# A change to a kernel

A Trainium2 kernel in Tile. Each change is traced through the code before it is run; then its result is given, and at the end why.

## The inputs

From the reference program:

~~~python
D_MODEL = 1024
BATCH = 1
SEQ = 512
DEPTH = 1
MEM_LEN = 256
CONV_W = D_MODEL
CONV_K = 3
SB_HEADS = 8
SB_HEAD_DIM = 128
SB_W = SB_HEADS * SB_HEAD_DIM
Q_BLOCK = 128
X_HEADS = 4
X_HEAD_DIM = D_MODEL // X_HEADS
D_FF = 2816
RMS_EPS = 1e-6
PROJ_SIZES = (CONV_W, CONV_W, CONV_W, SB_W, SB_W, SB_W, D_MODEL, D_MODEL)
kernel_name = 'hybrid_conv_stickbreak_macaron_layer'
_drawn_inputs = setup_inputs
def setup_inputs(seed: int = 0) -> dict:
    key = jax.random.key(seed)
    ks = jax.random.split(key, 21)
    f32 = jnp.float32
    def dense(k, shape):
        return jax.random.normal(k, shape, f32) * (shape[0] ** -0.5)
    def gain(k):
        return 1.0 + 0.01 * jax.random.normal(k, (D_MODEL,), f32)
    return {
        'x': jax.random.normal(ks[0], (BATCH, SEQ, D_MODEL), f32),
        'mem': jax.random.normal(ks[1], (BATCH, MEM_LEN, D_MODEL), f32),
        'g_ffn1': gain(ks[2]),
        'w_ffn1_gu': dense(ks[3], (D_MODEL, 2 * D_FF)),
        'w_ffn1_down': dense(ks[4], (D_FF, D_MODEL)),
        'g_mix': gain(ks[5]),
        'w_in': dense(ks[6], (D_MODEL, sum(PROJ_SIZES))),
        'b_gate': 0.01 * jax.random.normal(ks[7], (2 * D_MODEL,), f32),
        'conv_w': jax.random.normal(ks[8], (CONV_K, CONV_W), f32) * (CONV_K ** -0.5),
        'w_conv_out': dense(ks[9], (CONV_W, D_MODEL)),
        'w_attn_out': dense(ks[10], (SB_W, D_MODEL)),
        'w_o': dense(ks[11], (D_MODEL, D_MODEL)),
        'g_cross': gain(ks[12]),
        'g_mem': gain(ks[13]),
        'w_cq': dense(ks[14], (D_MODEL, D_MODEL)),
        'w_ckv': dense(ks[15], (D_MODEL, 2 * D_MODEL)),
        'w_co': dense(ks[16], (D_MODEL, D_MODEL)),
        'g_ffn2': gain(ks[17]),
        'w_ffn2_gu': dense(ks[18], (D_MODEL, 2 * D_FF)),
        'w_ffn2_down': dense(ks[19], (D_FF, D_MODEL)),
        'g_final': gain(ks[20]),
    }
def setup_inputs(seed=0):
    import zlib
    import numpy as np
    out = dict(_drawn_inputs(seed))
    spreads = {}
    factors = {'g_ffn1': 8.0,
     'g_mix': 6.147,
     'b_gate': 33.378,
     'g_cross': 64.0,
     'g_mem': 64.0,
     'g_ffn2': 64.0,
     'g_final': 34.837}
    for name, (base, spread) in spreads.items():
        noise = np.random.default_rng([zlib.crc32(name.encode()), seed]).standard_normal(out[name].shape)
        drawn = base * np.exp(spread * noise) if base else spread * noise
        out[name] = __import__('jax').numpy.asarray(drawn.astype(out[name].dtype))
    for name, factor in factors.items():
        out[name] = (out[name] * factor).astype(out[name].dtype)
    return out
~~~

## The kernel

This version passes the check below. Parts that the changes do not touch are left out, as marked.

~~~python
# ... lines 1 to 4 stand in the diff
from concourse._compat import with_exitstack
from concourse.masks import make_identity
F32 = mybir.dt.float32
F32R = mybir.dt.float32r
I32 = mybir.dt.int32
AF = mybir.ActivationFunctionType
ALU = mybir.AluOpType
AX = mybir.AxisListType
P = 128
S = 512
D = 1024
KC = D // P
M = 256
FF = 2816
FC = FF // P
# ... lines 20 to 53 stand in the diff
    ident = cpool.tile([P, P], F32, name="ident")
    ones = cpool.tile([P, P], F32, name="ones")
    nc.gpsimd.memset(ones, 1.0)
    scratch = spool.tile([P, 1], F32, tag="scratch", name="scratch", bufs=1)
    nc.scalar.activation(scratch, ones[:, :1], AF.Copy)
    warm = zbank()
    for _ in range(8):
# ... lines 61 to 64 left out
    nc.gpsimd.affine_select(out=fence[:, :P], in_=fence[:, :P], pattern=[[1, P]], compare_op=ALU.is_gt,
                            fill=0.0, base=0, channel_multiplier=-1)
    nc.gpsimd.affine_select(out=fence[:, 2 * P:], in_=fence[:, 2 * P:], pattern=[[1, 2 * P]],
                            compare_op=ALU.is_gt, fill=0.0, base=-P, channel_multiplier=-1)
    ceil = cpool.tile([P, S], F32, name="ceil")
    ones_r = cpool.tile([P, P], F32R, name="ones_r")
    nc.vector.tensor_scalar(out=ones_r, in0=ones, scalar1=1.0, scalar2=None, op0=ALU.mult)
# ... lines 72 to 78 stand in the diff
        nc.vector.tensor_scalar(out=negtri, in0=tri, scalar1=-1.0, scalar2=None, op0=ALU.mult)
        nc.vector.tensor_scalar(out=ceil, in0=fence, scalar1=1.0e4, scalar2=-1.0e4, op0=ALU.mult, op1=ALU.add)
    def mul(out_, a, b):
        nc.vector.tensor_tensor(out=out_, in0=a, in1=b, op=ALU.mult)
    def split_hi(hi, src, scale=None):
        if scale is None:
            nc.scalar.activation(hi, src, AF.Copy)
        else:
            nc.scalar.activation(hi, src, AF.Copy, scale=scale)
    def split_lo(lo, src, hi, scale=None):
        if scale is None:
            nc.vector.tensor_tensor(out=lo, in0=src, in1=hi.bitcast(F32), op=ALU.subtract)
        else:
            nc.vector.scalar_tensor_tensor(out=lo, in0=src, scalar=scale, in1=hi.bitcast(F32),
                                           op0=ALU.mult, op1=ALU.subtract)
    def split(src, scale=None):
        hi = act_tile(F32R)
        lo = act_tile(F32R)
        split_hi(hi, src, scale)
        split_lo(lo, src, hi, scale)
        return hi, lo
    def split_narrow(src, scale=None):
        t = act_tile(F32R)
        hi, lo = t[:, :M], t[:, M:]
# ... lines 103 to 105 left out
    def split_some(src, c):
        hi = act_tile(F32R)
        lo = act_tile(F32R)
# ... lines 109 to 111 left out
    def mm3(ps, wh, wl, xh, xl, first, last, **kw):
        nc.tensor.matmul(ps, wh, xh, start=first, stop=False, **kw)
        nc.tensor.matmul(ps, wh, xl, start=False, stop=False, **kw)
        nc.tensor.matmul(ps, wl, xh, start=False, stop=last, **kw)
    prog = []
    def step(fn, block=None, half=0, width=P):
        prog.append((fn, block, half, width))
    def run():
        order = [n for n, s in enumerate(prog) if s[1] is not None]
        blocks = []
        for n in order:
            if not any(b is prog[n][1] for b in blocks):
                blocks.append(prog[n][1])
# ... lines 125 to 131 stand in the diff
            _, block, half, width = prog[n]
            at = next(i for i, b in enumerate(blocks) if b is block)
# ... lines 134 to 141 stand in the diff
            parts[n] = tuple(t[:, :m].rearrange("p (k c) -> p k c", c=width) for t in (hi, lo))
        ready = used = 0
        for n, (fn, block, _, _) in enumerate(prog):
            want = 0 if n == 0 else used + 1 if block is None else used + 1 + AHEAD
            while ready < min(want, len(order)):
                prepare(order[ready])
                ready += 1
            if block is None:
                fn()
# ... lines 151 to 156 stand in the diff
            held.append(fn)
        else:
            fn()
    def hold():
        held.append(None)
    def release():
        fns = held[1:]
        held.clear()
        for fn in fns:
            fn()
    def tile_step(block, half, xs, evac, n=S, k0=0, ktot=KC, box=None):
        box = {} if box is None else box
        def fn(hi, lo):
            nk = hi.shape[1]
            if k0 == 0:
                box["ps"] = bank((P, n))
            ps = box["ps"]
            for k in range(nk):
                mm3(ps, hi[:, k, :], lo[:, k, :], *xs[k0 + k], k0 + k == 0, k0 + k == ktot - 1)
            if k0 + nk == ktot:
                evacuate(lambda: evac(ps))
# ... lines 178 to 184 stand in the diff
                    if q == 0:
                        ps[t] = bank()
                    c = slice(t * P, (t + 1) * P)
                    for k in range(2):
                        kk = 2 * q + k
                        xh, xl = xs[kk]
                        nc.tensor.matmul(ps[t], xh[:, c], hi[:, k, :], start=kk == 0, stop=False)
                        nc.tensor.matmul(ps[t], xh[:, c], lo[:, k, :], start=False, stop=False)
                        nc.tensor.matmul(ps[t], xl[:, c], hi[:, k, :], start=False, stop=kk == KC - 1)
                    if q == 3:
                        evacuate(lambda t=t: evac(t, ps[t]))
            step(fn, blocks[q // 2], q % 2, 512)
    class Norm:
        def __init__(self, n=S):
            self.n, self.acc = n, None
        def square(self, h):
            sq = act_tile()[:, :self.n]
            nc.scalar.activation(sq, h, AF.Square)
            return sq
        def add(self, h):
            sq = self.square(h)
            if self.acc is None:
                self.acc = sq
            else:
                nc.vector.tensor_tensor(out=self.acc, in0=self.acc, in1=sq, op=ALU.add)
        def reduce(self, last=None):
            nt = self.n // P
            ps = zbank()
            parts = [self.acc] if last is None else [self.acc, last]
            for part in parts:
                for t in range(nt):
# ... lines 216 to 223 stand in the diff
            y0 = spool.tile([P, nt], I32, tag="ny0", name=nm("ny0"))
            nc.vector.tensor_scalar(out=y0, in0=yi, scalar1=-1.0, scalar2=float(0x5F3759DF),
                                    op0=ALU.mult, op1=ALU.add)
            y = y0.bitcast(F32)
            for _ in range(3):
                a = spool.tile([P, nt], F32, tag="na", name=nm("na"))
                nc.vector.scalar_tensor_tensor(out=a, in0=y, scalar=-0.5, in1=y, op0=ALU.mult, op1=ALU.mult)
                b = spool.tile([P, nt], F32, tag="nb", name=nm("nb"))
# ... lines 232 to 236 left out
        def diagonal(self):
            self.dg = act_tile(F32R), act_tile(F32R)
            for t in range(self.n // P):
                hi, lo = (d[:, t * P:(t + 1) * P] for d in self.dg)
                y = self.cols[:, t:t + 1]
                nc.vector.tensor_scalar(out=hi, in0=ident, scalar1=y, scalar2=None, op0=ALU.mult)
                nc.vector.scalar_tensor_tensor(out=lo, in0=ident, scalar=y, in1=hi.bitcast(F32),
                                               op0=ALU.mult, op1=ALU.subtract)
        def spread(self, copy=None):
            ps = zbank()[:, :self.n]
            for i, d in enumerate(self.dg):
                nc.tensor.matmul(ps, ones_r, d[:, :self.n], start=i == 0, stop=i == 1)
            self.row = act_tile()[:, :self.n]
            if copy is None:
                nc.vector.tensor_copy(out=self.row, in_=ps)
            else:
                copy(self.row, ps)
        def spread_and_release(self):
# ... lines 255 to 340 stand in the diff
        f = act_tile()
        nc.vector.scalar_tensor_tensor(out=f, in0=ps, scalar=float(P) ** -0.5, in1=rm.row,
                                       op0=ALU.mult, op1=ALU.mult)
        qk["q", hd] = split(f)
    def ev_k(hd, ps):
        f = act_tile()
        mul(f, ps, rm.row)
        qk["k", hd] = split(f)
# ... lines 349 to 365 left out
    def scores(hd):
# ... lines 367 to 376 left out
        nc.scalar.activation(t, t, AF.Exp, scale=-1.0)
# ... lines 378 to 384 left out
        hi, lo = wide_tile(F32R), wide_tile(F32R)
# ... lines 386 to 395 left out
    def sticks(hd):
        z = zs.pop(hd)
        t, sp, after = sps.pop(hd)
        for b in (2, 1, 0):
            if b == 2:
                sums = [(slice(256, S), negtri, sp, slice(1152, WIDE)), (slice(0, 256), negones, sp, slice(1152, WIDE)),
                        (slice(0, 256), negtri, sp, slice(896, 1152))]
            else:
                c = slice((b + 1) * P, S)
                sums = [(c, negones, after[b], c), (spans[b], negtri, sp, regions[b])]
# ... lines 406 to 412 left out
        ah, al = sp
# ... lines 414 to 416 left out
    def gather(hd, late):
        y = bank()
        ah, al = av.pop(hd)
# ... lines 420 to 451 left out
    def ev_gate(m, j, ps, sig=True):
# ... lines 453 to 455 left out
        if sig:
            sigmoid(m, j)
    def sigmoid(m, j):
        nc.scalar.activation(gates[m, j], gates[m, j], AF.Sigmoid, bias=col((B_GC, B_GS)[j], m))
    gate_blocks = [w_gate[m] for m in range(KC)]
    def gate_step(m, j, sig=True):
        tile_step(gate_blocks[m], j, xm, lambda ps: ev_gate(m, j, ps, sig))
# ... lines 463 to 469 stand in the diff
    step(lambda: mul(row2, rm.row, rm.row))
    values(0)
    cb_blocks = [w_cb[i] for i in range(KC // 2)]
    for hd in range(HEADS):
        late = hd < LATE
        step(lambda hd=hd: scores(hd))
        if hd < HEADS - 1:
# ... lines 477 to 483 left out
        step(lambda hd=hd: sticks(hd))
        tile_step(cx, 1, xm, lambda ps, hd=hd: ev_cx(hd, ps))
        tile_step(cb_blocks[hd // 2], hd % 2, xm, lambda ps, late=late: ev_cb(late, ps))
        step(lambda hd=hd, late=late: gather(hd, late))
# ... lines 488 to 506 left out
    for m in range(KC):
        block = w_mix[m]
        tile_step(block, 0, yc, lambda ps, m=m: ev_conv_out(m, ps))
        tile_step(block, 1, ys, lambda ps, m=m: ev_attn_out(m, ps))
    xc, rc = [], Norm()
    def after_mixer(m, ps):
        nc.vector.tensor_tensor(out=h[m], in0=ps, in1=h[m], op=ALU.add)
        xc.append(split(h[m], col(G_CROSS, m)))
# ... lines 515 to 521 stand in the diff
        t = mx.pop()
        for k in range(KC):
            mx.append(split_narrow(t[:, k, :], col(G_MEM, k)))
            rmem.add(t[:, k, :])
    for i in range(KC // 2):
        block = w_o[i]
        for j in range(2):
            tile_step(block, j, mg, lambda ps, m=2 * i + j: after_mixer(m, ps))
# ... lines 530 to 547 left out
    for u in range(XH):
        block = w_ck[u]
# ... lines 550 to 562 left out
    def softmax(hd):
        for two in range(2):
# ... lines 565 to 577 left out
            for i in range(2):
                nc.scalar.activation(e[:, i * M:(i + 1) * M], sc[:, i * M:(i + 1) * M], AF.Exp, bias=nb[:, i:i + 1],
                                     scale=scl["pos"][:, 2 * two + i:2 * two + i + 1], accum_out=sm[:, i:i + 1])
            rec = spool.tile([P, 2], F32, tag="rec", name=nm("rec"))
            nc.vector.reciprocal(out=rec, in_=sm)
            for i in range(2):
                half = e[:, i * M:(i + 1) * M]
                nc.vector.tensor_scalar(out=half, in0=half, scalar1=rec[:, i:i + 1], scalar2=None, op0=ALU.mult)
                es[hd, 2 * two + i] = half
    def turn(hd):
        pt = [bank(), bank()]
        for t in range(4):
            for mc in range(2):
                nc.tensor.transpose(out=pt[mc][:, t * P:(t + 1) * P], in_=es[hd, t][:, mc * P:(mc + 1) * P],
                                    identity=ident)
        pts[hd] = [split(ps) for ps in pt]
# ... lines 594 to 614 left out
    step(lambda: turn(1))
    step(lambda: softmax(2))
    cq_steps(3)
    step(lambda: mix(1))
    step(lambda: turn(2))
    step(lambda: softmax(3))
    cross_values(1)
# ... lines 622 to 713 stand in the diff
    return np.ascontiguousarray(
        w.reshape(k // P, P, n // 256, 2, P).transpose(2, 1, 3, 0, 4).reshape(n // 256, P, -1))
def _paired(a, b):
    import numpy as np
# ... lines 718 to 726 stand in the diff
    return np.ascontiguousarray(w.reshape(2, 4, P, n, 512).transpose(3, 0, 2, 1, 4).reshape(n, 2, P, 2048))
def kernel(**inputs):
    import numpy as np
    import concourse.bacc as bacc
    from concourse.bass_utils import run_bass_kernel_spmd
    i = {k: np.asarray(v) for k, v in inputs.items()}
    cb, cc, cx, q, k, v, gc, gs = (i["w_in"][:, D * n:D * (n + 1)] for n in range(8))
# ... lines 734 to 747 stand in the diff
        "w_cb": _tiles(cb),
        "w_gate": _paired(gc, gs),
        "w_mix": _paired(i["w_conv_out"], i["w_attn_out"]),
        "w_o": _tiles(i["w_o"]),
        "w_ck": _tiles(i["w_ckv"][:, :D]),
# ... lines 753 to 769 stand in the diff
~~~

## The check

Each version is built for the chip and then run in the instruction-level simulator with its race detector on. The run must end, and the outputs must be finite and agree with the reference within bounds. A version can fail by a data race, a semaphore race, a deadlock, NaN or inf, wrong values, a read of memory that it has not written, or a refusal by the build. The simulator fills memory that was never written with NaN and refuses most reads of bytes that still belong to an earlier tile. Tile gives a tile its slot at its first write; tiles of one tag take their slots in the order in which the code first writes them, while other ready work may be reordered; a deadlock over slots is found when the kernel is built.

## Change 1, to the kernel above

~~~diff
--- before.py
+++ after.py
@@ -1,4 +1,4 @@
-from contextlib import ExitStack
+from contextlib import ExitStack, contextmanager
 import concourse.bass as bass
 import concourse.tile as tile
 from concourse import mybir
@@ -20,34 +20,50 @@
 HEADS = 8
 XH = 4
 EPS = 1e-6
-G_FFN1, G_MIX, G_CROSS, G_MEM, G_FFN2, G_FINAL = (8 * i for i in range(6))
-B_GC, B_GS = 48, 56
-CW = 64
-NCONST = 88
-DOWN = ((0, 8), (8, 7), (15, 7))
+G_FFN1, G_MIX, G_CROSS, G_MEM, G_FFN2 = (8 * i for i in range(5))
+B_GC, B_GS = 40, 48
+CW = 56
+NCONST = 80
+BLOCKS = tuple((n, min(512, FF - n)) for n in range(0, FF, 512))
+def _pairs():
+    out = []
+    for n, w in BLOCKS:
+        c, m = n // P, w // P // 2
+        out += [(c + j, c + m + j) for j in range(m)]
+    return out
+PAIRS = _pairs()
+SEGS = ((0, 6), (6, 5))
+PRODUCTS = ((1, "A"), (5, "C"), (6, "A"), (2, "B"), (7, "A"), (4, "A"), (3, "C"))
 WIDE = 1408
 AHEAD = 2
+UNITS_AHEAD, LOADS_AHEAD, WBUFS = 3, 4, 5
 @with_exitstack
-def layer_kernel(ctx, tc, xt, memt, consts, w_gu1, w_dn1, w_qk, w_v, w_cx, w_cb, w_gate,
-                 w_mix, w_o, w_ck, w_cv, w_cq, w_co, w_gu2, w_dn2, out):
+def layer_kernel(ctx, tc, xt, xr, memt, consts, g_final, w_gu1, w_dn1, w_dt1, w_qk, w_v, w_cx, w_cb, w_gate,
+                 w_mix, w_o, w_ck, w_cv, w_cq, w_co, w_gu2, w_dn2, w_dt2, out):
     nc = tc.nc
     cpool = ctx.enter_context(tc.tile_pool(name="cpool", bufs=1))
-    wpool = ctx.enter_context(tc.tile_pool(name="wpool", bufs=3))
-    apool = ctx.enter_context(tc.tile_pool(name="apool", bufs=61))
     spool = ctx.enter_context(tc.tile_pool(name="spool", bufs=4))
-    psum = ctx.enter_context(tc.tile_pool(name="psum", bufs=5, space=bass.MemoryType.PSUM))
+    psum = ctx.enter_context(tc.tile_pool(name="psum", bufs=8, space=bass.MemoryType.PSUM))
+    dram = ctx.enter_context(tc.tile_pool(name="dram", bufs=1, space=bass.MemoryType.DRAM))
+    pools = {}
+    @contextmanager
+    def phase(**bufs):
+        with ExitStack() as s:
+            for name, n in bufs.items():
+                pools[name] = s.enter_context(tc.tile_pool(name=nm(name), bufs=n, reuse_waits="tile"))
+            yield
     names = {}
     def nm(base):
         names[base] = names.get(base, 0) + 1
         return f"{base}{names[base]}"
     def act_tile(dt=F32, shape=(P, S)):
-        return apool.tile(list(shape), dt, tag="A", name=nm("a"))
+        return pools["a"].tile(list(shape), dt, tag="A", name=nm("a"))
     def wide_tile(dt=F32):
-        return apool.tile([P, WIDE], dt, tag="Z", name=nm("w"), bufs=3)
+        return pools["a"].tile([P, WIDE], dt, tag="Z", name=nm("w"), bufs=3)
     def bank(shape=(P, S)):
         return psum.tile(list(shape), F32, tag="ps", name=nm("ps"))
     def zbank():
-        return psum.tile([P, S], F32, tag="z", name=nm("z"), bufs=3)
+        return psum.tile([P, S], F32, tag="ps", name=nm("z"))
     cst = cpool.tile([P, NCONST], F32, name="cst")
     def col(base, i):
         return cst[:, base + i:base + i + 1]
@@ -72,7 +88,7 @@
     negones = cpool.tile([P, P], F32R, name="negones")
     negtri = cpool.tile([P, P], F32R, name="negtri")
     def late_constants():
-        tri = act_tile(F32, (P, P))
+        tri = act_tile()[:, :P]
         nc.gpsimd.affine_select(out=tri, in_=ones, pattern=[[-1, P]], compare_op=ALU.is_ge, fill=0.0,
                                 base=0, channel_multiplier=1)
         nc.vector.tensor_scalar(out=negones, in0=ones, scalar1=-1.0, scalar2=None, op0=ALU.mult)
@@ -125,7 +141,7 @@
         raws, parts = [], {}
         def load():
             block = blocks[len(raws)]
-            raw = wpool.tile([P, 2048], F32, tag="raw", name=nm("raw"), bufs=2)
+            raw = pools["w"].tile([P, 2048], F32, tag="raw", name=nm("raw"), bufs=2)
             nc.sync.dma_start(out=raw[:, :block.shape[-1]], in_=block)
             raws.append(raw)
         def prepare(n):
@@ -134,8 +150,8 @@
             while len(raws) < min(at + 2, len(blocks)):
                 load()
             m = block.shape[-1] // 2
-            hi = wpool.tile([P, 1024], F32R, tag="whi", name=nm("whi"))
-            lo = wpool.tile([P, 1024], F32R, tag="wlo", name=nm("wlo"))
+            hi = pools["w"].tile([P, 1024], F32R, tag="whi", name=nm("whi"))
+            lo = pools["w"].tile([P, 1024], F32R, tag="wlo", name=nm("wlo"))
             src = raws[at][:, half * m:(half + 1) * m]
             split_hi(hi[:, :m], src)
             split_lo(lo[:, :m], src, hi[:, :m])
@@ -151,6 +167,7 @@
             else:
                 fn(*parts.pop(n))
                 used += 1
+        prog.clear()
     held = []
     def evacuate(fn):
         if held:
@@ -178,7 +195,6 @@
         step(fn, block, half)
     def rows_steps(blocks, xs, ntok, evac):
         ps = {}
-        blocks = [blocks[0], blocks[1]]
         for q in range(4):
             def fn(hi, lo, q=q):
                 for t in range(ntok):
@@ -216,8 +232,11 @@
                     nc.tensor.matmul(ps[:, t:t + 1], part[:, t * P:(t + 1) * P], ones[:, 0:1],
                                      start=part is self.acc and t == 0, stop=part is parts[-1],
                                      skip_group_check=True)
+            self.newton(ps[:, :nt])
+        def newton(self, sums):
+            nt = self.n // P
             v = spool.tile([P, nt], F32, tag="nv", name=nm("nv"))
-            nc.vector.tensor_scalar(out=v, in0=ps[:, :nt], scalar1=1.0 / D, scalar2=EPS, op0=ALU.mult, op1=ALU.add)
+            nc.vector.tensor_scalar(out=v, in0=sums, scalar1=1.0 / D, scalar2=EPS, op0=ALU.mult, op1=ALU.add)
             yi = spool.tile([P, nt], I32, tag="nyi", name=nm("nyi"))
             nc.vector.tensor_scalar(out=yi, in0=v.bitcast(I32), scalar1=1, scalar2=None,
                                     op0=ALU.logical_shift_right)
@@ -255,86 +274,270 @@
             self.diagonal()
             self.spread()
             release()
-    def ffn(xs, r, w_gu, w_dn, evac, lead=None, finish=None):
-        a, gate = [], {}
-        def gated(ps):
-            g = act_tile()
-            mul(g, ps, r.row)
-            nc.scalar.activation(g, g, AF.Silu)
-            gate["g"] = g
-        def up(ps):
-            u = act_tile()
-            mul(u, ps, r.row)
-            mul(u, u, gate["g"])
-            if len(a) < 3:
-                w = wide_tile(F32R)
-                hi, lo = w[:, :S], w[:, S:2 * S]
-                split_hi(hi, u)
-                split_lo(lo, u, hi)
-                a.append((hi, lo))
-            else:
-                a.append(split(u))
-        evacs = gated, up
-        n = 0
-        for i in range(FC):
-            block = w_gu[i]
-            if i == 0 and lead is not None:
-                lead(block, evacs)
-                continue
-            for j in range(2):
-                tile_step(block, j, xs, evacs[j])
-                n += 1
-                if n == 1:
-                    step(r.reduce)
-                if n == 2:
-                    step(r.spread_and_release)
-        for i in range(KC // 2):
-            boxes = {}, {}
-            off = 0
-            if finish is not None and i == KC // 2 - 1:
-                finish(w_dn[i], a)
-                break
-            for k0, nk in DOWN:
-                block = w_dn[i][:, off:off + nk * 256]
-                off += nk * 256
-                for j in range(2):
-                    tile_step(block, j, a, lambda ps, m=2 * i + j: evac(m, ps), k0=k0, ktot=FC, box=boxes[j])
+    SIDE = (1, 2, 4, 5, 6, 7, 3)
+    class Weights:
+        def __init__(self, tiles, n):
+            self.src, self.n, self.t = tiles, n, {}
+            self.size = [q[0].shape[-1] for q in tiles]
+        def load(self, q, u):
+            t = pools["w"].tile([P, 1024], F32, tag="raw", name=nm("raw"))[:, :self.size[u]]
+            nc.sync.dma_start(out=t, in_=self.src[u][q])
+            self.t[q, u] = t
+        def loads(self):
+            return [(self, q, u) for q in range(4) for u in range(len(self.src))]
+        NEEDS = {1: (0,), 5: (0, 1), 6: (0, 1, 2), 2: (3,), 7: (1, 2), 4: (3,), 3: (2,)}
+        def make(self, i, u):
+            t = self.t
+            b11, b12, b22 = (t.get((q, u)) for q in range(3))
+            def sum_(out, a, b, op=ALU.subtract):
+                nc.gpsimd.tensor_tensor(out=out, in0=a, in1=b, op=op)
+            if i == 5:
+                t["T1", u] = pools["w"].tile([P, 1024], F32, tag="raw", name=nm("raw"))[:, :self.size[u]]
+                sum_(t["T1", u], b12, b11)
+            elif i == 6:
+                sum_(b12, b22, b12)
+                sum_(b11, b12, b11, ALU.add)
+            elif i == 4:
+                sum_(t[3, u], t[3, u], b11)
+            src = {1: b11, 2: t.get((3, u)), 3: b22, 4: t.get((3, u)), 5: t.get(("T1", u)), 6: b11, 7: b12}[i]
+            hi, lo = (pools["w"].tile([P, 1024], F32R, tag=tag, name=nm(tag), bufs=WBUFS) for tag in ("whi", "wlo"))
+            m = self.size[u]
+            split_hi(hi[:, :m], src)
+            split_lo(lo[:, :m], src, hi[:, :m])
+            return [(hi[:, j:j + self.n], lo[:, j:j + self.n]) for j in range(0, m, self.n)]
+    class Plan:
+        def __init__(self):
+            self.steps, self.units, self.loads = [], [], []
+        def step(self, fn):
+            self.steps.append((fn, None))
+        def block(self, w, side, evac, before=()):
+            self.loads += w.loads()
+            banks = {}
+            def product(place, i, name, units, t):
+                parts = [x for u in units for x in u.parts]
+                if place in (0, 1, 3):
+                    banks[name, t] = bank((P, w.n))
+                ps = banks[name, t]
+                for k, (bh, bl) in enumerate(parts):
+                    ah, al = side(i, k, t)
+                    first, last = k == 0, k == len(parts) - 1
+                    kw = dict(skip_group_check=place not in (0, 1, 3))
+                    nc.tensor.matmul(ps, ah, bh, start=first and place in (0, 1, 3), stop=False, **kw)
+                    nc.tensor.matmul(ps, ah, bl, start=False, stop=False, **kw)
+                    nc.tensor.matmul(ps, al, bh, start=False, stop=last, **kw)
+                evac(i, t, ps)
+            for place, (i, name) in enumerate(PRODUCTS):
+                if place in before:
+                    self.step(before[place])
+                units = [Unit(w, i, u) for u in range(len(w.src))]
+                self.units += units
+                for t in range(2):
+                    self.steps.append((lambda place=place, i=i, name=name, units=units, t=t:
+                                       product(place, i, name, units, t), units))
+        def run(self):
+            made = loaded = 0
+            def load(upto):
+                nonlocal loaded
+                while loaded < min(upto, len(self.loads)):
+                    w, q, u = self.loads[loaded]
+                    w.load(q, u)
+                    loaded += 1
+            place = {id(u): n for n, u in enumerate(self.units)}
+            index = {(id(w), q, u): n for n, (w, q, u) in enumerate(self.loads)}
+            for fn, units in self.steps:
+                if units is not None:
+                    upto = min(place[id(units[-1])] + 1 + UNITS_AHEAD, len(self.units))
+                    while made < upto:
+                        x = self.units[made]
+                        need = max(index[id(x.w), q, x.u] for q in Weights.NEEDS[x.i])
+                        load(need + 1 + LOADS_AHEAD)
+                        x.parts = x.w.make(x.i, x.u)
+                        made += 1
+                fn()
+    class Unit:
+        def __init__(self, w, i, u):
+            self.w, self.i, self.u, self.parts = w, i, u, None
+    def up(g, r, w_gu, before):
+        plan, parts, sums = Plan(), {}, {}
+        hidden = [dram.tile([P, 7, n, 256], F32, name=nm("hidden")) for _, n in SEGS]
+        def half(t):
+            return t.rearrange("p (k c) -> p k c", c=256)
+        def prepare():
+            x = [pools["e"].tile([P, 4, S], F32, tag="E", name=nm("x")) for _ in range(2)]
+            a11, a21, a12, a22 = (x[k][:, :, s:s + 256] for k in range(2) for s in (0, 256))
+            def put(i, src):
+                hi, lo = (pools["s"].tile([P, 1024], F32R, tag="side", name=nm("s")) for _ in range(2))
+                nc.scalar.activation(half(hi), src, AF.Copy)
+                nc.vector.tensor_tensor(out=half(lo), in0=src, in1=half(hi).bitcast(F32), op=ALU.subtract)
+                parts[i] = hi, lo
+            def sum_(eng, a, b, op):
+                t = half(pools["w"].tile([P, 1024], F32, tag="raw", name=nm("raw")))
+                eng.tensor_tensor(out=t, in0=a, in1=b, op=op)
+                return t
+            for k in range(KC):
+                nc.scalar.activation(x[k // 4][:, k % 4, :], h[k], AF.Copy, scale=col(g, k))
+                if k == 3:
+                    put(1, a11)
+            s1 = sum_(nc.vector, a21, a22, ALU.add)
+            put(5, s1)
+            s2 = sum_(nc.vector, s1, a11, ALU.subtract)
+            put(6, s2)
+            put(2, a12)
+            put(7, sum_(nc.gpsimd, a11, a21, ALU.subtract))
+            put(4, a22)
+            put(3, sum_(nc.gpsimd, a12, s2, ALU.subtract))
+        def side(i, k, t):
+            c = slice(k * 256 + t * P, k * 256 + (t + 1) * P)
+            return tuple(x[:, c] for x in parts[i])
+        def evac_of(b, n):
+            a = {}
+            def small():
+                return act_tile()[:, :n]
+            def rr(t):
+                return r.cols[:, t:t + 1]
+            def fused(out, ps, t):
+                nc.vector.scalar_tensor_tensor(out=out, in0=ps, scalar=rr(t), in1=out, op0=ALU.mult, op1=ALU.add)
+            def evac(i, t, ps):
+                if i == 1:
+                    a["g", t] = small()
+                    nc.scalar.activation(a["g", t], ps, AF.Copy, scale=rr(t))
+                elif i == 6:
+                    a["u", t] = small()
+                    nc.scalar.activation(a["u", t], ps, AF.Copy, scale=rr(t))
+                elif i == 2:
+                    fused(a["g", t], ps, t)
+                    nc.scalar.activation(a["g", t], a["g", t], AF.Silu)
+                elif i == 7:
+                    a["u", t + 2] = small()
+                    nc.scalar.activation(a["u", t + 2], ps, AF.Copy, scale=rr(t + 2))
+                    fused(a["u", t + 2], a["C", t], t + 2)
+                elif i == 5:
+                    a["C", t] = ps
+                elif i == 4:
+                    a["g", t + 2] = small()
+                    nc.scalar.activation(a["g", t + 2], ps, AF.Silu, scale=rr(t + 2))
+                    mul(a["g", t + 2], a["g", t + 2], a.pop(("u", t + 2)))
+                elif i == 3:
+                    fused(a["u", t], ps, t)
+                    mul(a["g", t], a["g", t], a.pop(("u", t)))
+            return a, evac
+        def turn(a, j, m, place):
+            e = pools["e"].tile([P, 8, 256], F32, tag="E", name=nm("e"))
+            for c, (chunk, order) in enumerate(((j, (2, 3, 0, 1)), (j + m, (0, 1, 2, 3)))):
+                ps = bank()
+                for n, t in enumerate(order):
+                    nc.tensor.transpose(out=ps[:, n * P:(n + 1) * P], in_=a["g", t][:, chunk * P:(chunk + 1) * P],
+                                        identity=ident)
+                nc.scalar.activation(e[:, 2 * c:2 * c + 2, :].rearrange("p k c -> p (k c)"), ps, AF.Copy)
+            a21, a11, a12, a22, s1, s2, s3, s4 = (e[:, q, :] for q in range(8))
+            for out_, x, y, op in ((s1, a21, a22, ALU.add), (s2, s1, a11, ALU.subtract),
+                                   (s3, a11, a21, ALU.subtract), (s4, a12, s2, ALU.subtract)):
+                nc.gpsimd.tensor_tensor(out=out_, in0=x, in1=y, op=op)
+            seg = next(n for n, (p, q) in enumerate(SEGS) if p <= place < p + q)
+            nc.sync.dma_start(out=hidden[seg][:, :, place - SEGS[seg][0], :], in_=e[:, 1:, :])
+        place, late, row = 0, None, 0
+        for b, (_, n) in enumerate(BLOCKS):
+            rows = 4 * n // 1024
+            per = 1024 // n
+            units = 4 // per
+            w = Weights([[w_gu[row + q * units + u] for q in range(4)] for u in range(units)], n)
+            row += 4 * units
+            a, evac = evac_of(b, n)
+            turns = {}
+            if late is not None:
+                for slot, job in zip((2, 4), late):
+                    turns[slot] = job
+            if b == 0:
+                plan.step(prepare)
+                plan.step(before)
+            plan.block(w, side, evac, turns)
+            m = n // P // 2
+            late = [lambda a=a, j=j, m=m, p=place + j: turn(a, j, m, p) for j in range(m)]
+            place += m
+        for job in late:
+            plan.step(job)
+        plan.run()
+        return hidden
+    def down(hidden, ht, w_dn, w_dt, before, done):
+        plan, row, tail = Plan(), 0, 0
+        for s, (_, n) in enumerate(SEGS):
+            tiles = [[w_dn[row + q * (n // 2) + u] for q in range(4)] for u in range(n // 2)]
+            row += 4 * (n // 2)
+            if n % 2:
+                tiles.append([w_dt[tail + q] for q in range(4)])
+                tail += 4
+            parts = {}
+            def part(i, s=s, n=n, parts=parts):
+                src = pools["s"].tile([P, n * 256], F32, tag="hid", name=nm("hid"), bufs=3)
+                nc.sync.dma_start(out=src, in_=hidden[s][:, SIDE.index(i)].rearrange("p n c -> p (n c)"))
+                hi, lo = (pools["s"].tile([P, n * 256], F32R, tag=tag, name=nm(tag), bufs=3) for tag in ("shi", "slo"))
+                split_hi(hi, src)
+                split_lo(lo, src, hi)
+                parts[i] = hi, lo
+            def side(i, k, t, parts=parts):
+                c = slice(k * 256 + t * P, k * 256 + (t + 1) * P)
+                return tuple(x[:, c] for x in parts[i])
+            held = {}
+            def evac(i, t, ps, s=s, held=held):
+                def add(tok, half, src):
+                    o = ht[:, tok, half * 512:(half + 1) * 512]
+                    nc.vector.scalar_tensor_tensor(out=o, in0=src, scalar=0.5, in1=o, op0=ALU.mult, op1=ALU.add)
+                if i in (1, 2):
+                    add(t, 0, ps)
+                elif i in (6, 3):
+                    add(t, 1, ps)
+                elif i == 5:
+                    add(t + 2, 1, ps)
+                elif i == 7:
+                    add(t + 2, 1, ps)
+                elif i == 4:
+                    add(t + 2, 0, ps)
+                if s == len(SEGS) - 1:
+                    done(i, t)
+            jobs = {p: (lambda p=p, part=part: part(PRODUCTS[p][0])) for p in range(7)}
+            if s == 0:
+                first = jobs[0]
+                jobs[0] = lambda first=first: (first(), before())
+            plan.block(Weights(tiles, 512), side, evac, jobs)
+        plan.run()
     h_all = cpool.tile([P, KC, S], F32, name="h")
     h = [h_all[:, k, :] for k in range(KC)]
-    x1, r1 = [], Norm()
-    def lead(block, evacs):
-        src = block.rearrange("p (j k c) -> p j k c", j=2, c=P)
-        def fn():
-            hold()
-            raw = wpool.tile([P, 2, KC, P], F32, tag="raw", name=nm("raw"), bufs=2)
-            hi = [wpool.tile([P, KC, P], F32R, tag="whi", name=nm("whi")) for _ in range(2)]
-            lo = [wpool.tile([P, KC, P], F32R, tag="wlo", name=nm("wlo")) for _ in range(2)]
-            ps = [bank(), bank()]
-            for a, b in ((0, 1), (1, 2), (2, 4), (4, 6), (6, 8)):
-                nc.sync.dma_start(out=h_all[:, a:b, :], in_=xt[a:b].rearrange("k p s -> p k s"))
-                if a == 0:
-                    nc.sync.dma_start(out=cst, in_=consts)
-                nc.sync.dma_start(out=raw[:, :, a:b, :], in_=src[:, :, a:b, :])
-            for k in range(KC):
-                x1.append(split(h[k], col(G_FFN1, k)))
-                for j in range(2):
-                    split_hi(hi[j][:, k, :], raw[:, j, k, :])
-                    split_lo(lo[j][:, k, :], raw[:, j, k, :], hi[j][:, k, :])
-                for j in range(2):
-                    mm3(ps[j], hi[j][:, k, :], lo[j][:, k, :], *x1[k], k == 0, k == KC - 1)
-            for j in range(2):
-                evacuate(lambda j=j: evacs[j](ps[j]))
-        step(fn)
-        def squares():
-            for k in range(KC):
-                r1.add(h[k])
-        step(squares)
+    r1 = Norm()
     xm, rm = [], Norm()
-    def after_ffn1(m, ps):
-        nc.vector.scalar_tensor_tensor(out=h[m], in0=ps, scalar=0.5, in1=h[m], op0=ALU.mult, op1=ALU.add)
+    def load_x():
+        for a, b in ((0, 2), (2, 4), (4, 6), (6, 8)):
+            nc.sync.dma_start(out=h_all[:, a:b, :], in_=xt[a:b].rearrange("k p s -> p k s"))
+            if a == 0:
+                nc.sync.dma_start(out=cst, in_=consts)
+    def norm1():
+        for k in range(KC):
+            r1.add(h[k])
+        r1.reduce()
+    with phase(w=14):
+        with phase(s=14, e=3, a=12):
+            load_x()
+            hidden = up(G_FFN1, r1, w_gu1, norm1)
+        with phase(t=1, s=3, a=2):
+            ht = pools["t"].tile([P, S // P, D], F32, name="ht1")
+            nc.sync.dma_start(out=ht, in_=xr.rearrange("t p d -> p t d"))
+            sums = spool.tile([P, 4], F32, name="sums1", bufs=1)
+            def squares(i, t):
+                tok = {3: t, 4: t + 2}.get(i)
+                if tok is not None:
+                    sq = pools["a"].tile([P, D], F32, tag="sq", name=nm("sq"))
+                    nc.scalar.activation(sq, ht[:, tok, :], AF.Square, accum_out=sums[:, tok:tok + 1])
+            down(hidden, ht, w_dn1, w_dt1, lambda: None, squares)
+            rm.newton(sums)
+            turned = {}
+            for m in range(KC):
+                ps = bank()
+                for t in range(4):
+                    nc.tensor.transpose(out=ps[:, t * P:(t + 1) * P], in_=ht[:, t, m * P:(m + 1) * P], identity=ident)
+                nc.scalar.activation(h[m], ps, AF.Copy)
+    mixer_pools = phase(w=3, a=61)
+    mixer_pools.__enter__()
+    for m in range(KC):
         xm.append(split(h[m], col(G_MIX, m)))
-        rm.add(h[m])
-    ffn(x1, r1, w_gu1, w_dn1, after_ffn1, lead)
     row2 = act_tile()
     qk = {}
     def ev_q(hd, ps):
@@ -463,7 +666,6 @@
     LATE = 5
     step(hold)
     q_step(0)
-    step(rm.reduce)
     k_step(0)
     step(rm.spread_and_release)
     step(late_constants)
@@ -515,7 +717,7 @@
         rc.add(h[m])
     mx, rmem = [], Norm(M)
     def load_mem():
-        t = wpool.tile([P, KC, M], F32, tag="raw", name=nm("raw"), bufs=2)
+        t = pools["w"].tile([P, KC, M], F32, tag="raw", name=nm("raw"), bufs=2)
         nc.sync.dma_start(out=t, in_=memt.rearrange("p (k c) -> p k c", c=M))
         mx.append(t)
     def split_mem():
@@ -622,92 +824,48 @@
     step(lambda: turn(3))
     step(lambda: mix(2))
     step(lambda: mix(3))
-    xf, rf = [], Norm()
+    rf = Norm()
     def after_cross(m, ps):
         nc.vector.tensor_tensor(out=h[m], in0=ps, in1=h[m], op=ALU.add)
-        xf.append(split(h[m], col(G_FFN2, m)))
         rf.add(h[m])
     for i in range(KC // 2):
         block = w_co[i]
         for j in range(2):
             tile_step(block, j, os_, lambda ps, m=2 * i + j: after_cross(m, ps))
-    ro = Norm()
-    hg = {}
-    def after_ffn2(m, ps):
-        nc.vector.scalar_tensor_tensor(out=h[m], in0=ps, scalar=0.5, in1=h[m], op0=ALU.mult, op1=ALU.add)
-        ro.add(h[m])
-    def finish(blocks, a):
-        m0 = KC - 2
-        ps, kept = {}, {}
-        cols = slice(0, M), slice(M, S)
-        norms, last = (Norm(M), Norm(M)), {}
-        on_pool = range(KC), (KC - 1,)
-        def sums(j, half, hi, lo, k0, ks=None):
-            if k0 == 0:
-                ps[j, half] = bank((P, M))
-            for k in range(hi.shape[1]) if ks is None else ks:
-                xh, xl = a[k0 + k]
-                mm3(ps[j, half], hi[:, k, :], lo[:, k, :], xh[:, cols[half]], xl[:, cols[half]],
-                    k0 + k == 0, k0 + k == FC - 1)
-        def update(j, half):
-            hs = h[m0 + j][:, cols[half]]
-            nc.vector.scalar_tensor_tensor(out=hs, in0=ps[j, half], scalar=0.5, in1=hs, op0=ALU.mult, op1=ALU.add)
-            norms[half].acc = ro.acc[:, cols[half]]
-            if j == 0:
-                norms[half].add(hs)
-            else:
-                last[half] = norms[half].square(hs)
-        def store(half):
-            for m in range(0, KC, 2):
-                o = act_tile()
-                for i in range(2):
-                    eng = nc.gpsimd if m + i in on_pool[half] else nc.vector
-                    eng.tensor_tensor(out=o[:, i * M:(i + 1) * M], in0=hg[m + i][:, cols[half]],
-                                      in1=norms[half].row, op=ALU.mult)
-                nc.sync.dma_start(out=out[m:m + 2, :, cols[half]].rearrange("k p s -> p k s"),
-                                  in_=o.rearrange("p (k s) -> p k s", s=M))
-        def gain(m, c):
-            nc.scalar.activation(hg[m][:, c], h[m][:, c], AF.Copy, scale=col(G_FINAL, m))
-        def fn(j, k0, hi, lo):
-            if k0 + hi.shape[1] < FC:
-                for half in range(2):
-                    sums(j, half, hi, lo, k0)
-                return
-            sums(j, 0, hi, lo, k0)
-            kept[j] = hi, lo
-            update(j, 0)
-            if j == 0:
-                return
-            for m in range(m0):
-                hg[m] = act_tile()
-                gain(m, slice(0, S))
-            nk = hi.shape[1]
-            sums(0, 1, *kept[0], k0, range(nk // 2))
-            norms[0].reduce(last[0])
-            sums(0, 1, *kept[0], k0, range(nk // 2, nk))
-            norms[0].diagonal()
-            update(0, 1)
-            sums(1, 1, *kept[1], k0, range(nk - 2))
-            norms[0].spread(nc.scalar.copy)
-            sums(1, 1, *kept[1], k0, range(nk - 2, nk))
-            update(1, 1)
-            norms[1].reduce(last[1])
-            for j in range(2):
-                hg[m0 + j] = act_tile()
-                gain(m0 + j, slice(0, S))
-            norms[1].diagonal()
-            store(0)
-            norms[1].spread()
-            store(1)
-        off = 0
-        for k0, nk in DOWN:
-            block = blocks[:, off:off + nk * 256]
-            off += nk * 256
-            for j in range(2):
-                step(lambda hi, lo, j=j, k0=k0: fn(j, k0, hi, lo), block, j)
-    step(hold)
-    ffn(xf, rf, w_gu2, w_dn2, after_ffn2, finish=finish)
     run()
+    rf.reduce()
+    mixer_pools.__exit__(None, None, None)
+    with phase(w=14):
+        with phase(s=14, e=3, a=12):
+            hidden = up(G_FFN2, rf, w_gu2, lambda: None)
+        with phase(t=1, s=3, a=4):
+            ht = pools["t"].tile([P, S // P, D], F32, name="ht2")
+            gain = pools["t"].tile([P, D], F32, name="gain")
+            nc.sync.dma_start(out=gain, in_=g_final.partition_broadcast(P))
+            sums2 = spool.tile([P, 8], F32, name="sums2", bufs=1)
+            ro = Norm()
+            def turn_back():
+                for t in range(4):
+                    for half in range(2):
+                        ps = bank()
+                        for m in range(4):
+                            nc.tensor.transpose(out=ps[:, m * P:(m + 1) * P],
+                                                in_=h[4 * half + m][:, t * P:(t + 1) * P], identity=ident)
+                        nc.scalar.activation(ht[:, t, half * 512:(half + 1) * 512], ps, AF.Copy)
+            def squares2(i, t):
+                for tok, half in {2: ((t, 0),), 7: ((t + 2, 1),), 4: ((t + 2, 0),), 3: ((t, 1),)}.get(i, ()):
+                    sq = pools["a"].tile([P, 512], F32, tag="sq", name=nm("sq"))
+                    nc.scalar.activation(sq, ht[:, tok, half * 512:(half + 1) * 512], AF.Square,
+                                         accum_out=sums2[:, 4 * half + tok:4 * half + tok + 1])
+            down(hidden, ht, w_dn2, w_dt2, turn_back, squares2)
+            both = spool.tile([P, 4], F32, name="both", bufs=1)
+            nc.vector.tensor_tensor(out=both, in0=sums2[:, :4], in1=sums2[:, 4:], op=ALU.add)
+            ro.newton(both)
+            for t in (2, 3, 0, 1):
+                o = pools["a"].tile([P, D], F32, tag="o", name=nm("o"))
+                nc.vector.scalar_tensor_tensor(out=o, in0=ht[:, t, :], scalar=ro.cols[:, t:t + 1], in1=gain,
+                                               op0=ALU.mult, op1=ALU.mult)
+                nc.sync.dma_start(out=out[t], in_=o)
 def _tiles(w):
     import numpy as np
     k, n = w.shape
@@ -718,9 +876,27 @@
     k, n = a.shape
     both = np.stack([w.reshape(k // P, P, n // P, P).transpose(2, 1, 0, 3) for w in (a, b)], axis=2)
     return np.ascontiguousarray(both.reshape(n // P, P, -1))
-def _grouped(w):
+def _quads(w, k1, k2, n1, n2, two):
     import numpy as np
-    return np.ascontiguousarray(np.concatenate([_tiles(w[a * P:(a + n) * P]) for a, n in DOWN], axis=2))
+    out = []
+    for ks, (n, m) in ((k1, n1), (k1, n2), (k2, n2), (k2, n1)):
+        q = np.stack([w[c * P:(c + 1) * P, n:n + m] for c in ks])
+        out.append(q.reshape(len(ks) // two, two, P, m).transpose(0, 2, 1, 3).reshape(-1, P, two * m))
+    return np.concatenate(out)
+def _up(w):
+    import numpy as np
+    k1, k2 = range(KC // 2), range(KC // 2, KC)
+    return np.concatenate([_quads(w, k1, k2, (n, m), (FF + n, m), 1024 // m) for n, m in BLOCKS])
+def _down(w):
+    import numpy as np
+    whole, rest = [], []
+    for a, n in SEGS:
+        k1, k2 = ([p[i] for p in PAIRS[a:a + n]] for i in range(2))
+        even = n // 2 * 2
+        whole.append(_quads(w, k1[:even], k2[:even], (0, 512), (512, 512), 2))
+        if n > even:
+            rest.append(_quads(w, k1[even:], k2[even:], (0, 512), (512, 512), 1))
+    return np.concatenate(whole), np.concatenate(rest)
 def _halves(w):
     import numpy as np
     n = w.shape[1] // 512
@@ -734,14 +910,19 @@
     def chan(a):
         return a.reshape(-1, P).T
     consts = np.concatenate(
-        [chan(i[n]) for n in ("g_ffn1", "g_mix", "g_cross", "g_mem", "g_ffn2", "g_final", "b_gate")]
+        [chan(i[n]) for n in ("g_ffn1", "g_mix", "g_cross", "g_mem", "g_ffn2", "b_gate")]
         + [chan(i["conv_w"])], axis=1)
+    dn1, dt1 = _down(i["w_ffn1_down"])
+    dn2, dt2 = _down(i["w_ffn2_down"])
     arrays = {
         "xt": i["x"][0].T.reshape(KC, P, S),
+        "xr": i["x"][0].reshape(S // P, P, D),
         "memt": i["mem"][0].T.reshape(KC, P, M).transpose(1, 0, 2).reshape(P, KC * M),
         "consts": consts,
-        "w_gu1": _paired(i["w_ffn1_gu"][:, :FF], i["w_ffn1_gu"][:, FF:]),
-        "w_dn1": _grouped(i["w_ffn1_down"]),
+        "g_final": i["g_final"].reshape(1, D),
+        "w_gu1": _up(i["w_ffn1_gu"]),
+        "w_dn1": dn1,
+        "w_dt1": dt1,
         "w_qk": _paired(q, k),
         "w_v": _halves(v),
         "w_cx": _paired(cc, cx),
@@ -753,17 +934,18 @@
         "w_cv": _halves(i["w_ckv"][:, D:]),
         "w_cq": _tiles(i["w_cq"]),
         "w_co": _tiles(i["w_co"]),
-        "w_gu2": _paired(i["w_ffn2_gu"][:, :FF], i["w_ffn2_gu"][:, FF:]),
-        "w_dn2": _grouped(i["w_ffn2_down"]),
+        "w_gu2": _up(i["w_ffn2_gu"]),
+        "w_dn2": dn2,
+        "w_dt2": dt2,
     }
-    nc = bacc.Bacc("TRN2", target_bir_lowering=False, num_devices=1)
+    nc = bacc.Bacc("TRN2", target_bir_lowering=False, num_devices=1, dynamic_dma_scratch_size=1024)
     feed, args = {}, []
     for name, a in arrays.items():
         a = np.ascontiguousarray(a)
         feed[f"in_{name}"] = a
         args.append(nc.dram_tensor(f"in_{name}", a.shape, mybir.dt.from_np(a.dtype), kind="ExternalInput").ap())
-    args.append(nc.dram_tensor("out_t", (KC, P, S), F32, kind="ExternalOutput").ap())
+    args.append(nc.dram_tensor("out_t", (S // P, P, D), F32, kind="ExternalOutput").ap())
     with tile.TileContext(nc) as tc:
         layer_kernel(tc, *args)
     r = run_bass_kernel_spmd(nc, [feed], core_ids=[0])
-    return np.ascontiguousarray(r.results[0]["out_t"].reshape(D, S).T).reshape(1, S, D)
+    return np.ascontiguousarray(r.results[0]["out_t"]).reshape(1, S, D)
~~~

### Trace

1. Inventory in diff order.
 - Constants: G_FINAL leaves, CW becomes 56, NCONST 80; BLOCKS, PAIRS, SEGS, PRODUCTS, WBUFS are new.
 - Pools: wpool/apool become `pools[...]` opened by `phase`; PSUM becomes one tag "ps" with 8 bufs; a DRAM pool is added.
 - `tri` becomes a slice of a full act tile; `run` gains `prog.clear()`; `rows_steps` loses its list copy; `newton` is split out of `reduce`.
 - `ffn` becomes Weights/Plan/Unit/up/down: tags raw, whi, wlo, side, E, A, hid, shi, slo, sq, o.
 - Load, norm, mixer entry and the final norm are rewritten; `out` is now token-major.
 - Host: `_quads`, `_up`, `_down`, xr, g_final, DMA scratch 1024.

2. Constants: consts are five gains (40 columns), b_gate 16 (40 to 55) and conv_w 24 (56 to 79). That gives 80, equal to NCONST, with B_GC 40, B_GS 48 and CW 56 in place.

3. Is the seven-product algebra right? `make`: product 5 uses T1=B12-B11. Product 6 overwrites b12 with B22-B12 (T3) and b11 with T3+B11 (T2). Product 4 makes B21-T2, which is -T4. Bank A gathers P1, +P6, +P7, +P4 with that negative; C gathers P5, +P3; B holds P2. In `up`, C11=P1+P2 (copied at 1, fused at 2). C12=(P1+P6)+(P5+P3), from u[t] at 6 and fused at 3. C22=A at 7 plus C while C is still only P5. C21=A at 4. All four are the Winograd sums. `down` adds the same snapshots with factor 0.5: (1,2) to (t,0), (6,3) to (t,1), (5,7) to (t+2,1), 4 to (t+2,0).

4. In-place weights: product 2 reads t[3] before product 4 alters it, and 7 reads b12 after 6 made T3. Unit order 1,5,6,2,7,4,3 is program order, and Tile tracks each overwrite against earlier readers.

5. Accumulating after a read: places 0, 1, 3 use start=True at k=0 on a fresh bank. Later products use start=False over the same columns, so written-bits are set and they add, as the Trainium skill's PSUM page describes; by that page the hardware allows a synchronised mid-group read. The bank is one Tile tensor, so evacuation and next matmul are ordered. Six banks per block plus two for `turn` make 8.

6. Layouts. `_quads` order (k1,n1),(k1,n2),(k2,n2),(k2,n1) matches q=0..3 as b11, b12, b22, B21. Up, m=512: two=2, two tiles per quadrant; last block m=256: two=4, one tile; both are [P,1024]. Down seg 0: six chunks, three tiles. Seg 1: two plus one tail of 512 columns from w_dt, and `size[u]` handles it. `turn`: chunk j ordered (2,3,0,1) gives a21,a11; chunk j+m gives a12,a22; PAIRS uses the same (c+j, c+m+j). `e[:,1:]` stores a11,a12,a22,s1,s2,s3,s4, exactly SIDE=(1,2,4,5,6,7,3).

7. whi/wlo slots in `down`: 3 units per product, UNITS_AHEAD 3, so 6 tiles against WBUFS 5. Can that lock? At the first product 1u0..1u2 and 5u0..5u1 fill five; 5u2 waits for 1u0's release, after product 1's matmuls. Those need only parts already split and free banks, nothing behind 5u2. Work proceeds on PE, so this is a stall, not a cycle.

8. raw slots in `down`: seg 0 has loads 0..11. Making product 2 (need index 11) calls load(16), so 16 tiles are wanted while seg 0's twelve live on: 14 slots, indices 14 and 15 wait for b12 of 7u0 and 7u1. Those splits need whi slots freed by product 6's matmuls. Product 6's `part(6)` DMA was emitted by the preceding step, ahead of the waiting loads on sync. Units of 7 take no raw tile themselves. The wait ends.
 In `up`: 8 loads + 2 T1 + next loads stays within 14. Act tiles: four old g plus g0,g1,u0,u1, then u2,u3 after the slot-4 turn, under 12.

9. `rows_steps`: without the list, `blocks[q // 2]` on a DRAM access pattern may yield a new object per call, while `run` compares with `is`. Then a block is loaded twice, each copy used with its own half; data are the same, cost only. How values are passed is left out.

10. Space in the up phase, in bytes: raw 14*4096=57344; whi+wlo 40960; side 57344; E 24576; A 24576; sum 204800. Printed cpool: h 16384, cst 320, five [P,P] tiles 2560, ceil 2048: 21312. Together 226112. Limit: 224 KiB is 229376, less scratch 1024 (against the usual 16 KiB on the skill's SBUF page) is about 228,200, leaving about 2,100. Printed spool tags in 32-byte slots come to roughly 900. `fence` (its allocation is left out) could cost 2048 more if it is an F32 tile in cpool; that would overrun. The deciding line is not printed, so this remains the chief risk, not a finding.

11. Down phases: first 98304+16384+55296+8192; second 198656 in all; both smaller. Mixer phase 182784 fits.

12. Reads before writes: `squares` takes tok t at product 3 and t+2 at product 4, each last to touch its row. `squares2` takes halves after 2, 7, 4, 3, likewise final. All 4 and 8 accumulator columns are written before `newton`. Does `turn_back` precede the first add? Yes, it sits in jobs[0], ahead of product 1. `hidden` is a Tile DRAM tile, so its stores order the loads. `rr` columns exist because `before` runs as a step before product 1, and rf.reduce precedes phase two.

13. Operands: gpsimd sums touch SBUF only; `fused` has one PSUM tensor input; matmul width is at most 512. What `g_final.partition_broadcast(P)` gives on a (1,D) pattern no page states.

14. Weighing: no data fault or slot cycle follows from the printed code. The riskiest access is reading banks A and C between accumulations, closed by Tile's tracking on `ps`. The narrow SBUF total is the main way to fail, by refusal of the build. Forecast: it passes.

Verdict before the run: it passes the check (chance of passing: 64 in 100).

### Result

The version was refused by the build.

~~~text
ValueError: Not enough space for pool "a1" with 24 kb per partition, max_allocated=0 in MemoryType.SB. There was 22.46875 kb per partition left
  Pool allocated at kernel.py:53
  line 949, in kernel: layer_kernel(tc, *args)
~~~

## Trying a fix

Step 10 feared this overrun. Pool "a1" is the first up phase's `a=12`: 12 tiles of 2048 bytes are the 24 kb asked for, and 22.46875 kb are left, so 1568 bytes are missing. The extra 2048 bytes are likely `fence`. `ceil` takes another 2048 in cpool but serves only the mixer; moving it there keeps every slot count.

~~~diff
--- before.py
+++ after.py
@@ -83,5 +83,4 @@
     nc.gpsimd.affine_select(out=fence[:, 2 * P:], in_=fence[:, 2 * P:], pattern=[[1, 2 * P]],
                             compare_op=ALU.is_gt, fill=0.0, base=-P, channel_multiplier=-1)
-    ceil = cpool.tile([P, S], F32, name="ceil")
     ones_r = cpool.tile([P, P], F32R, name="ones_r")
     nc.vector.tensor_scalar(out=ones_r, in0=ones, scalar1=1.0, scalar2=None, op0=ALU.mult)
@@ -535,6 +534,7 @@
                     nc.tensor.transpose(out=ps[:, t * P:(t + 1) * P], in_=ht[:, t, m * P:(m + 1) * P], identity=ident)
                 nc.scalar.activation(h[m], ps, AF.Copy)
-    mixer_pools = phase(w=3, a=61)
+    mixer_pools = phase(w=3, a=61, k=1)
     mixer_pools.__enter__()
+    ceil = pools["k"].tile([P, S], F32, name="ceil")
     for m in range(KC):
         xm.append(split(h[m], col(G_MIX, m)))
~~~

Moving `ceil` out frees 2 kb during the up phases: 24.46875 kb against 24, so 0.46875 kb stays free, in the second up phase too. The mixer phase grows from 182784 to 184832 bytes and fits. `late_constants` writes `ceil` inside `run()`, before the mixer pools close. Left-out lines might use it earlier, which is unlikely. The refusal may have hidden a deadlock over the raw slots of `down`, the larger risk. Chance of passing: 73 in 100.

The patched version passed the check.

The run confirms that 2048 bytes out of `cpool` are enough for both up phases, and that the feared deadlock over raw slots does not arise; it was not run on a chip. The patch cures the fault and keeps every buffer count. That `ceil` "serves only the mixer" guessed at left-out lines. `negones` and `negtri`, also written only in `late_constants`, could move likewise.

## Why change 1 failed

The deciding rule is that a pool must fit in the space left per partition beside every pool still open. `cpool` and `spool` are open for the whole kernel, so a constant that waits for the mixer is paid for in both up phases as well.

Before the change nothing came so near: `wpool` and `apool` held 182784 bytes, as the mixer phase did after it. An up phase asks for 204800, which is 22016 more, while the smaller DMA scratch gives back 15360 against the usual 16 KiB.

On a chip. The build refuses this version, so no program exists and nothing reaches a chip.

The trace in hindsight. Step 10 had the right pool total and a limit that is consistent with the message, then stopped at "The deciding line is not printed, so this remains the chief risk, not a finding." The printed code did place `fence`. Its `affine_select` calls run on `nc.gpsimd` before any `phase` is entered, when `pools = {}` is still empty, so `act_tile` could not supply it, and GpSimd cannot use PSUM. `late_constants` reads it in the mixer, so it persists through the first up phase. Its 512 columns show in `pattern=[[1, 2 * P]]` on `fence[:, 2 * P:]`; that each takes four bytes is likely, but its dtype is not printed.

Adding 2048 to 226112 gives 228160, only some tens of bytes below about 228,200, against the step's own 900 for `spool`: an overrun. If that budget is right, the message leaves about 1600 bytes for `spool` and for any tile in left-out lines; the step's 900 covered the printed `spool` tags alone. Step 14 then put a pass above a refusal that the sum already favoured.

The same step listed `ceil` at 2048 bytes without asking when it is used. The patched version shows that it need not be there during the up phases.

To carry over. When a change re-sizes pools to within a few KiB of the partition limit, count every tile of every pool that is open during the phase, whether or not the phase uses it. A tile whose allocation is hidden can be placed by when it is first used, since a pool not yet opened cannot hold it.
